# A change to a kernel

A Trainium2 kernel in raw Bass. Each change is traced through the code before it is run; then its result is given, and at the end why.

## The inputs

From the reference program:

~~~python
D_MODEL = 1024
BATCH = 1
SEQ = 256
DEPTH = 2
CHUNK = 128
N_SGU_GROUPS = 8
SGU_WIDTH = D_MODEL
SGU_GROUP = SGU_WIDTH // N_SGU_GROUPS
DIFF_HEAD_DIM = 64
N_DIFF_HEADS = D_MODEL // (2 * DIFF_HEAD_DIM)
DIFF_QK_WIDTH = N_DIFF_HEADS * 2 * DIFF_HEAD_DIM
DIFF_V_WIDTH = N_DIFF_HEADS * 2 * DIFF_HEAD_DIM
Q_BLOCK = 128
ROPE_THETA = 10000.0
N_BRANCH = 2
IN_WIDTH = 2 * SGU_WIDTH + 2 * DIFF_QK_WIDTH + DIFF_V_WIDTH + N_BRANCH * D_MODEL
SPLITS = [SGU_WIDTH, 2 * SGU_WIDTH, 2 * SGU_WIDTH + DIFF_QK_WIDTH,
          2 * SGU_WIDTH + 2 * DIFF_QK_WIDTH,
          2 * SGU_WIDTH + 2 * DIFF_QK_WIDTH + DIFF_V_WIDTH]
D_FF = 2816
ALPHA = (2.0 * DEPTH) ** 0.25
BETA = (8.0 * DEPTH) ** -0.25
LN_EPS = 1e-5
CHUNK_2 = 64
HEAD_DIM = 64
NORM_EPS = 1e-6
D_RWKV = D_MODEL // 2
N_RWKV_HEADS = D_RWKV // HEAD_DIM
D_CONV = D_MODEL // 2
CONV_WIDTH = 31
LORA_DECAY = 64
LORA_ICLR = 64
LORA_GATE = 128
GN_EPS = 1e-5 * HEAD_DIM
CONV_LN_EPS = 1e-5
N_C_LAYERS = DEPTH // 2
def setup_inputs(seed=0):
    out = dict(first_inputs(seed))
    for name, value in second_inputs(seed + 1).items():
        if name != "x":
            out[name + "_2"] = value
    return out
def setup_inputs(seed=0):
    import zlib
    import numpy as np
    out = dict(_drawn_inputs(seed))
    spreads = {}
    factors = {'gate_b': 8.0,
     'sgu_ln_g': 8.0,
     'sgu_ln_b': 8.0,
     'sgu_b': 8.0,
     'diff_ln_g': 8.0,
     'a_lnx_g_2': 4.812,
     'a_lnx_b_2': 3.525,
     'b_ln_g_2': 3.396,
     'b_ln_b_2': 3.613,
     'c_q_norm_g_2': 7.673,
     'c_k_norm_g_2': 8.0}
    for name, (base, spread) in spreads.items():
        noise = np.random.default_rng([zlib.crc32(name.encode()), seed]).standard_normal(out[name].shape)
        drawn = base * np.exp(spread * noise) if base else spread * noise
        out[name] = __import__('jax').numpy.asarray(drawn.astype(out[name].dtype))
    for name, factor in factors.items():
        out[name] = (out[name] * factor).astype(out[name].dtype)
    return out
~~~

## The kernel

This version passes the check below. Parts that the changes do not touch are left out, as marked.

~~~python
import math
from contextlib import ExitStack, contextmanager
import numpy as np
import concourse.bass as bass
import concourse.mybir as mybir
P = 128
T = 256
TB = T // P
D = 1024
KT = D // P
FF = 2816
STEP = 256
STEPS = FF // STEP
DEPTH = 2
HALF = 512
SLOTS = 6
UNIT = 2048
# ... lines 18 to 22 left out
HD = 64
# ... lines 24 to 37 left out
class Counts:
    def __init__(self, engine, held):
        self.engine, self.held, self.loops = engine, held, []
        self.seen = {n: 1 for n in STARTED}
    def so_far(self, name):
        v = self.seen.get(name, 0)
        for i, per_pass in self.loops:
            if per_pass.get(name, 0):
                v = i * per_pass[name] + v
        return v
    def count(self, name, k=1):
        self.seen[name] = self.seen.get(name, 0) + k
    def next(self, name, k=1):
        self.count(name, k)
        return self.so_far(name)
    def hold(self):
        self.engine.sem_inc(self.held, 1)
    @contextmanager
    def loop(self, n, which):
        per_pass = PER_PASS.get(which, {})
        before = dict(self.seen)
# ... lines 59 to 80 left out
def program(nc, a, out):
# ... lines 82 to 93 left out
    wf = [sb(f"wf{s}", [P, UNIT])[:, :] for s in range(4)]
    wh = [sb(f"wh{s}", [P, UNIT], f32r)[:, :] for s in range(4)]
    wl = [sb(f"wl{s}", [P, UNIT], f32r)[:, :] for s in range(4)]
# ... lines 97 to 103 left out
    hTh = [sb("hTh", [P, 2, T], f32r)]
    hTl = [sb("hTl", [P, 2, T], f32r)]
    assert nc.sbuf_base == hT_at + 2 * 4 * 2 * T
    hid = sb("hid", [P, TB, STEP])
    sil = sb("sil", [P, TB, STEP])
    gains = sb("gains", [P, 2, D])
    ident = sb("ident", [P, P])
    mhalf = sb("mhalf", [P, P + 1])
    scale = mhalf[:, P:P + 1]
# ... lines 113 to 116 left out
    ssq = sb("ssq", [P, 4])
    bank = [ctx.enter_context(nc.psum_tensor(f"bank{i}", [P, HALF], f32)) for i in range(8)]
# ... lines 119 to 131 left out
    for s, (f_at, h_at, l_at) in enumerate(((4096, 6144, 8192), (0, 10240, 12288)), 4):
        wf.append(part(f_at, UNIT))
        wh.append(over(f"wh{s}", h_at, UNIT)[:, :])
        wl.append(over(f"wl{s}", l_at, UNIT)[:, :])
    hTh.append(over("hTh1", 2048, 2, T))
    hTl.append(over("hTl1", 2560, 2, T))
# ... lines 138 to 146 left out
    rope1 = hid[:, :, :].rearrange("p b n -> p (b n)")
    rope2 = sil[:, :, :].rearrange("p b n -> p (b n)")
    qh, kh = ([t[:, w, :] for t in (hid, sil)] for w in range(2))
# ... lines 150 to 159 left out
    cs = part(14344, 2, TB, HD)
    tri = part(14600, P)
    lam_t = part(14728, 4, HD)
    lam_c = part(14984, 4)
    laminit = part(14988, DEPTH, 2)
    dgain = part(14992, P)
    negm_f, identb_f = part(15120, P), part(15248, 64)
    negm_wide, identb = negm_f.bitcast(bf16), identb_f.bitcast(bf16)
    negm = negm_wide[:, P:T]
# ... lines 169 to 175 stand in the diff
    new("tr", "xt_hi", "xt_ready", "x_ready", "gen0", "gen1")
    new("var", "rstd", "gains_ld", "dve", "act", "pool")
    new("sgu_ld", "v_ready", "sgw_tr", "sgw_ready", "sgu_mm", "ha_ready")
    new("rope", "rope_tr", "qk_ready")
    new("s_ready0", "s_ready1", "smax", "e_ready", "a_ready", "a_tr", "aT_ready", "o_ready", "o_out")
    new("o_sq", "hb_ready", "gate_on", "m_ready", "lam_e", "lam_s", "qh_ready", "out_st")
    new("sq", "x_new", "done", "head_var", "head_rstd", "c_ld", "sel_ready", "fsq", "fabs", "fln", "cumT_ready", "eT1_tr", "eT1_ready")
    new("mu_ld", "ab_ld", "late_ld", "q_ready", "prev0_ld", "prev1_ld", "lmix", "lora_ready", "lora_tr", "loraT_ready", "ups_mm", "za_ready")
    new("sag_ready", "g_ready", "cum_mm", "exp_ready", "tot_mm", "tot_ready", "kk_ready", "kk_sq", "k_new", "ab_ready", "rk_ready")
    new("cw_tr", "cw_ready", "glu_ready", "glu_tr", "gluT_ready", "conv_done", "convT", "conv_n", "yb_ready", "v_in")
    new("rows_tr", "rows_ready", "gram_mm", "gram_ready", "n_ready", "turned", "z_mm", "zp_ready", "d_mm", "d_ready", "dt_mm", "dt_ready")
    new("w_mm", "w_ready", "u_mm", "u_ready", "s_mm", "state_in", "y_mm", "yc_ready", "yc_sq", "ya_ready")
    new("made", "tap", "tap0", "tap_in", "rk_made", "bonus_done", "post_made")
    SEM = {n: ctx.enter_context(nc.semaphore(n)) for n in names}
# ... lines 190 to 227 left out
    lora_up = hid[:, :, :].rearrange("p b n -> p (b n)")
# ... lines 229 to 241 left out
    N_t, D_t, DT_t, Z_t = ([wf[s][:, g * HALF:(g + 1) * HALF].rearrange("p (a t) -> p a t", a=4) for g in range(4)]
# ... lines 243 to 262 left out
    cumh, cuml = hTh[0][0:FOX, 0, :], hTl[0][0:FOX, 0, :]
# ... lines 264 to 266 left out
    fabs = hid.rearrange("p b n -> p (b n)")[0:FOX, 0:T]
# ... lines 268 to 270 left out
    selr = wh[5][0:FOX, :].rearrange("p (a t) -> p a t", a=FOX)
    fsq = (rope1, rope2)
    @block.sync
    def _(sp):
        c = Counts(sp, SEM["held"])
        def load(s, *pieces):
            sp.wait_ge(SEM[f"lo{s}"], c.so_far(f"lo{s}"))
            c.count(f"lo{s}")
            for dst, src in pieces:
                sp.dma_start(dst, src).then_inc(SEM[f"ld{s}"], 16)
        def rows(w):
            return w.rearrange("(k p) n -> p k n", p=P)
        def up_unit(w1, w3, j, s, h):
            dst = wf[s].rearrange("p (k n) -> p k n", k=4)
            load(s, *((dst[:, :, m * STEP:(m + 1) * STEP],
                       rows(w)[:, 4 * h:4 * h + 4, ds(j * STEP, STEP)]) for m, w in enumerate((w1, w3))))
        def up(w1, w3, j, s):
            for h in range(2):
                up_unit(w1, w3, j, s + h, h)
        def down(w2, j, s=2):
            load(s, (wf[s].rearrange("p (k n) -> p k n", k=2), rows(w2[ds(j * STEP, STEP), :])))
        def half_panel(w, col, s, h):
            load(s, (wf[s].rearrange("p (k n) -> p k n", k=4), rows(w)[:, 4 * h:4 * h + 4, ds(col, HALF)]))
# ... lines 294 to 316 stand in the diff
            panel(w_in, 13 * HALF, 1)
            panel(w_br[0], HALF, 1)
            for p in range(2):
                panel(w_br[1], p * HALF, p)
            sp.wait_ge(SEM["hb_ready"], c.next("hb_ready", TB))
            up_unit(w1[1], w3[1], 0, 4, 0)
            for p in range(2):
                panel(w_out, p * HALF, p)
            up_unit(w1[1], w3[1], 0, 5, 1)
            ffn(w1[1], w3[1], w2[1], True)
        w1, w3, w2 = a["ffn_w_gate_2"], a["ffn_w_up_2"], a["ffn_w_down_2"]
        ffn(w1[0, 0], w3[0, 0], w2[0, 0])
# ... lines 329 to 332 left out
        load(0, (wf[0].rearrange("p (k n) -> p k n", k=KT), rows(wa)[:, :, 2560:2816]))
# ... lines 334 to 342 left out
        sp.wait_ge(SEM["y_mm"], c.next("y_mm", TB))
        ffn(w1[0, 1], w3[0, 1], w2[0, 1])
        ffn(w1[1, 0], w3[1, 0], w2[1, 0])
# ... lines 346 to 349 left out
        load(4, (wf[4][:, 0:KT * FOX].rearrange("p (k n) -> p k n", k=KT), rows(wc)[:, :, 4 * D:4 * D + FOX]))
# ... lines 351 to 354 left out
        sp.wait_ge(SEM["hb_ready"], c.next("hb_ready", 2 * TB))
        ffn(w1[1, 1], w3[1, 1], w2[1, 1])
        for b in range(TB):
            sp.wait_ge(SEM["done"], c.next("done"))
            sp.dma_start(out[0].rearrange("(b p) n -> p b n", p=P)[:, b, :], x[:, b, :]).then_inc(SEM["out_st"], 16)
        sp.wait_ge(SEM["out_st"], c.next("out_st", 16 * TB))
    @block.gpsimd
    def _(pool):
        c = Counts(pool, SEM["held"])
# ... lines 364 to 366 left out
        def power(dst, src, n, got, to):
            pool.wait_ge(SEM[got], c.next(got))
            pool.tensor_tensor(dst, src, mhalf[:, 0:n], ALU.pow).then_inc(SEM[to], 1)
        def norm(b):
            power(rstd[:, b:b + 1], ve[:, b:b + 1], 1, "var", "rstd")
        def pre_norm(b):
            power(rstd[:, b:b + 1], ve[:, b:b + 1], 1, "pre_var", "pre_rstd")
        def new_x():
            pool.wait_ge(SEM["x_ready"], c.next("x_ready", TB))
        def layer_norm(l, i):
# ... lines 377 to 383 stand in the diff
            gb = a["gate_b"][l]
            gains_load(gb[0:1, :], gb[1:2, :])
            pool.wait_ge(SEM["used5"], c.next("used5", 2))
            for dst, src in ((sgu_gb[:, 0, :], bcast_row(a["sgu_ln_g"][l:l + 1, :], D)),
                             (sgu_gb[:, 1, :], bcast_row(a["sgu_ln_b"][l:l + 1, :], D)),
                             (sgu_w, a["sgu_w"][l].rearrange("g t r -> t g r")),
                             (sgu_bT, a["sgu_b"][l].rearrange("g t -> t g")),
                             (part(14728, 256), bcast_row(a["lam"][l:l + 1].rearrange("a k n -> a (k n)"), 256)),
                             (dgain, bcast_row(a["diff_ln_g"][l:l + 1, :], P))):
                pool.dma_start(dst, src).then_inc(SEM["sgu_ld"], 16)
            for b in range(TB):
                norm(b)
# ... lines 396 to 399 left out
            c.count("used5")
# ... lines 401 to 403 left out
            for b in range(TB):
                norm(b)
# ... lines 406 to 410 left out
        def two_norms(l, post, pre_l, pre):
            gains_load(g2[l, post:post + 1, :], g2[pre_l, pre:pre + 1, :])
            for b in range(TB):
                norm(b)
# ... lines 415 to 421 left out
        for dst, src in ((mu_lora, bcast_row(mu[0:1, 1536:1792], LORA)), (mu_k, bcast_row(mu[0:1, RW:2 * RW], RW)),
                         (decay_base, bcast_row(a["a_decay_base_2"], RW))):
            pool.dma_start(dst, src).then_inc(SEM["mu_ld"], 16)
        two_norms(0, 1, 0, 2)
        pool.dma_start(gflat[:, 0:1538], a["c_masks"]).then_inc(SEM["ab_ld"], 16)
        pool.wait_ge(SEM["used5"], c.next("used5", 2))
# ... lines 428 to 430 left out
        for dst, src in ((lora_up[0:64, :], a["a_decay_up_2"][0]),
                         (lora_up[64:128, :], a["a_iclr_up_2"][0])):
            pool.dma_start(dst, src).then_inc(SEM["ab_ld"], 16)
        pool.wait_ge(SEM["pool"], c.next("pool"))
        def shift(dst, src, got):
            pool.wait_ge(SEM["q_ready"], c.next("q_ready"))
            pool.dma_start(dst[1:P, :, :], src[0:P - 1, :, :]).then_inc(SEM[got], 16)
            pool.dma_start(dst[0:1, 1, :], src[P - 1:P, 0, :]).then_inc(SEM[got], 16)
        shift(lora_p, lora_q, "prev0_ld")
        for dst, src in ((gate_up, a["a_gate_up_2"][0]), (k_a, bcast_row(a["a_k_a_2"], RW)),
                         (iclr_base, bcast_row(a["a_iclr_base_2"], RW))):
            pool.dma_start(dst, src).then_inc(SEM["ab_ld"], 16)
        shift(kp, kq, "prev1_ld")
        for dst, src in ((convw_rows[0:31, :], a["b_conv_w_2"][0]), (convw_rows[31:32, :], a["b_conv_b_2"]),
                         (mu_r, bcast_row(mu[0:1, 0:RW], RW))):
            pool.dma_start(dst, src).then_inc(SEM["ab_ld"], 16)
# ... lines 447 to 451 left out
        for dst, src in ((r_k, bcast_row(a["a_r_k_2"].rearrange("o h n -> o (h n)"), RW)),
                         (conv_g, bcast_row(a["b_ln_g_2"], RW)), (conv_b, bcast_row(a["b_ln_b_2"], RW)),
                         (lnx_g, bcast_row(a["a_lnx_g_2"], RW)), (lnx_b, bcast_row(a["a_lnx_b_2"], RW))):
            pool.dma_start(dst, src).then_inc(SEM["late_ld"], 16)
        shift(kp, kq, "prev0_ld")
        shift(kp, kq, "prev1_ld")
        def product(dst, s0, s1, op=ALU.mult):
            pool.tensor_tensor(dst, s0, s1, op).then_inc(SEM["made"], 1)
# ... lines 460 to 481 left out
        for b in range(TB):
            norm(b)
# ... lines 484 to 492 left out
        for dst, src in loads:
            pool.dma_start(dst, src).then_inc(SEM["c_ld"], 16)
# ... lines 495 to 498 left out
        pool.wait_ge(SEM["used5"], c.next("used5", 3))
# ... lines 500 to 508 left out
        for b in range(TB):
            norm(b)
    @block.scalar
    def _(act):
        c = Counts(act, SEM["held"])
        def prep(s, dmas=1):
            act.wait_ge(SEM[f"ld{s}"], c.next(f"ld{s}", 16 * dmas))
            act.wait_ge(SEM[f"used{s}"], c.so_far(f"used{s}"))
            c.count(f"used{s}")
            act.activation(wh[s], wf[s], ACT.Copy).then_inc(SEM[f"hi{s}"], 1)
        def take_x(b, banks=(6, 7)):
            for r in range(2):
                act.wait_ge(SEM["tr"], c.next("tr"))
                act.activation(xTh[:, 4 * r:4 * r + 4, b * P:(b + 1) * P],
                               bank[banks[r]][:, :].rearrange("p (k t) -> p k t", k=4), ACT.Copy).then_inc(SEM["xt_hi"], 1)
        def silu(b, bk):
            act.activation(sil[:, b, :], bank[bk][:, 0:STEP], ACT.Silu).then_inc(SEM["h_silu"], 1)
        def first_up(b, bk):
            act.wait_ge(SEM["up"], c.next("up"))
            silu(b, bk)
        def take_hidden(b, i):
            act.wait_ge(SEM["ht_tr"], c.next("ht_tr"))
            act.activation(hTh[i][:, :, b * P:(b + 1) * P],
                           bank[6][:, :].rearrange("p (k t) -> p k t", k=2)[:, :, b * P:(b + 1) * P], ACT.Copy)\
               .then_inc(SEM["ht_hi"], 1)
        def square_sum(b):
            if b == 0:
                act.wait_ge(SEM["half"], c.next("half"))
            else:
                act.wait_ge(SEM["used3"], c.so_far("used3"))
            for h in range(2):
                act.activation(y[:, b, h * HALF:(h + 1) * HALF], bank[2 * b + h][:, :], ACT.Square,
                               accum_out=ssq[:, 2 * b + h:2 * b + h + 1]).then_inc(SEM["sq"], 1)
        def new_square_sum(b):
# ... lines 543 to 549 stand in the diff
            prep(2)
            if before[1]:
                new_square_sum(1)
            first_up(0, 4)
            take_hidden(0, 1)
            first_up(0, 5)
            take_x(1)
            take_hidden(0, 0)
            act.wait_ge(SEM["used5"], c.so_far("used5"))
            silu(1, 4)
            take_hidden(1, 1)
            prep(0, 2)
            act.wait_ge(SEM["used1"], c.so_far("used1"))
            silu(1, 5)
# ... lines 564 to 569 stand in the diff
                act.wait_ge(SEM["used1"], c.so_far("used1"))
                for b in range(TB):
                    silu(b, 4 + b)
                prep(1, 2)
                act.wait_ge(SEM["ht_tr"], c.next("ht_tr"))
                act.activation(hTh[0][:, :, :], bank[6][:, :].rearrange("p (k t) -> p k t", k=2), ACT.Copy)\
                   .then_inc(SEM["ht_hi"], 1)
                prep(2)
            if after:
                lead, norm = after
                prep(4, lead)
            first_up(0, 4)
            take_hidden(0, 1)
            if after:
                prep(5, lead)
            if not after or norm[0]:
                square_sum(0)
            else:
                c.count("half")
            if after:
                prep(0, lead)
                if norm[1]:
                    new_square_sum(0)
            act.wait_ge(SEM["used1"], c.so_far("used1"))
            silu(1, 5)
            take_hidden(1, 1)
            if after:
                take_x(0, (4, 7))
        def into_mixer(norm):
            if norm[0]:
                square_sum(1)
            prep(1)
            if norm[1]:
                new_square_sum(1)
            prep(2)
            take_x(1)
            prep(3)
        def out_of_mixer(norm):
            if norm[0]:
                square_sum(0)
            else:
                c.count("half")
            prep(0, 2)
            if norm[1]:
                new_square_sum(0)
            take_x(0)
        def evac(s, at, fn):
            act.wait_ge(SEM[f"used{s}"], c.so_far(f"used{s}"))
            for b in range(TB):
                ins = fn(b, bank[2 * b + at][:, :])
            ins.then_inc(SEM[f"gen{at}"], 1)
            c.count(f"gen{at}")
# ... lines 622 to 637 stand in the diff
            evac(5, 1, to_uv(0, 0))
            evac(1, 0, to_uv(0, 1))
            preps(0)
            evac(3, 1, to_uv(1, 0))
            preps(1)
            evac(1, 0, to_uv(1, 1))
            preps(0)
            act.wait_ge(SEM["lam_s"], c.next("lam_s"))
            act.activation(lam_c[:, 0:2], lam_c[:, 0:2], ACT.Exp).then_inc(SEM["lam_e"], 1)
            def take_panel(n):
                for b in range(TB):
                    act.wait_ge(SEM["rope_tr"], c.next("rope_tr"))
                    act.activation(qkT[:, n // 2, 4 * (n % 2):4 * (n % 2) + 4, b * P:(b + 1) * P],
                                   bank[6 + b][:, :].rearrange("p (h t) -> p h t", h=4), ACT.Copy,
# ... lines 652 to 657 left out
            evac(3, 1, lambda b, t: act.activation(val[:, b, 0:HALF], t, ACT.Copy))
            take_panel(3)
            preps(1)
            evac(1, 0, lambda b, t: act.activation(val[:, b, HALF:D], t, ACT.Copy))
# ... lines 662 to 670 left out
            def take_turned():
                act.wait_ge(SEM["a_tr"], c.next("a_tr"))
                act.activation(aT, bank[6][:, 0:384].rearrange("p (k t) -> p k t", k=3), ACT.Copy).then_inc(SEM["aT_ready"], 1)
            def take_output(h):
# ... lines 675 to 680 left out
                act.activation(y[:, :, h * P:(h + 1) * P], bank[7][:, 0:T].rearrange("p (b e) -> p b e", b=TB), ACT.Copy)\
                   .then_inc(SEM["o_out"], 1)
                c.count("o_out")
            for h, s in enumerate((2, 3, 0, 1, 2, 3, 2, 3)):
# ... lines 685 to 688 left out
                if h == 6:
                    take_x(0, (1, 3))
                if h:
                    take_output(h - 1)
            take_x(1, (4, 5))
# ... lines 694 to 701 left out
            take_x(0)
            preps(1)
            take_x(1)
# ... lines 705 to 717 left out
        act.wait_ge(SEM["used5"], c.so_far("used5"))
# ... lines 719 to 731 left out
        act.activation(loraT, bank[4][:, :].rearrange("p (w t) -> p w t", w=2), ACT.Copy).then_inc(SEM["loraT_ready"], 1)
# ... lines 733 to 738 left out
        act.activation(convw, bank[5][:, 0:P].rearrange("p (c j) -> p c j", c=4), ACT.Copy).then_inc(SEM["cw_ready"], 1)
        prep(2)
        def lora_out(b):
# ... lines 742 to 745 left out
            act.activation(g_t[:, b, :], bank[4][:, :], ACT.Copy).then_inc(SEM["g_ready"], 1)
# ... lines 747 to 762 left out
        for b in range(TB):
            act.wait_ge(SEM["glu_tr"], c.next("glu_tr"))
            act.activation(gluT[:, :, CONV - 1 + b * P:CONV - 1 + (b + 1) * P],
                           bank[6 + b][:, :].rearrange("p (c t) -> p c t", c=4), ACT.Copy).then_inc(SEM["gluT_ready"], 1)
# ... lines 767 to 770 left out
        def take_rows(g, w):
            act.wait_ge(SEM["rows_tr"], c.next("rows_tr"))
            q = 2 * (g % 2)
            act.activation(rows_T[g // 2][:, q:q + 2, w:4:2, :],
                           bank[4 + g][:, :].rearrange("p (q w t) -> p q w t", q=2, w=2), ACT.Copy).then_inc(SEM["rows_ready"], 1)
        def copied(dst, g, at, got, to):
            act.wait_ge(SEM[got], c.next(got))
            act.activation(dst[g], bank[at + g % 2][:, :].rearrange("p (a t) -> p a t", a=4), ACT.Copy).then_inc(SEM[to], 1)
        def taken(dst, b, bk, got, to):
            act.wait_ge(SEM[got], c.next(got))
            act.activation(dst[:, b, :], bank[bk][:, :], ACT.Copy).then_inc(SEM[to], 1)
# ... lines 782 to 805 left out
        def silu_conv(b):
            act.wait_ge(SEM["conv_n"], c.next("conv_n"))
            act.activation(y_conv[:, b, :], y_conv[:, b, :], ACT.Silu).then_inc(SEM["yb_ready"], 1)
# ... lines 809 to 825 left out
        def norm_in(s, at, half, squares=fsq):
# ... lines 827 to 831 left out
            for b in range(TB):
                act.activation(squares[b], y[:, b, half * HALF:(half + 1) * HALF], ACT.Square).then_inc(SEM["fsq"], 1)
        def take_heads(w, half, banks=(6, 7)):
# ... lines 835 to 861 left out
        act.wait_ge(SEM["ld4"], c.next("ld4", 16))
        act.wait_ge(SEM["used4"], c.so_far("used4"))
        c.count("used4")
        act.activation(wh[4][:, 0:KT * FOX], wf[4][:, 0:KT * FOX], ACT.Copy).then_inc(SEM["hi4"], 1)
# ... lines 866 to 919 left out
    def _(dve):
        c = Counts(dve, SEM["held"])
        def low(s):
            dve.wait_ge(SEM[f"hi{s}"], c.next(f"hi{s}"))
            c.count(f"used{s}")
            c.count(f"lo{s}")
            dve.tensor_tensor(wl[s], wf[s], wh[s].bitcast(f32), ALU.subtract).then_inc(SEM[f"lo{s}"], 1)
# ... lines 927 to 932 left out
        def take_x(b, banks=(6, 7)):
            for r in range(2):
                dve.wait_ge(SEM["xt_hi"], c.next("xt_hi"))
                at = slice(4 * r, 4 * r + 4), slice(b * P, (b + 1) * P)
                dve.tensor_tensor(xTl[:, at[0], at[1]], bank[banks[r]][:, :].rearrange("p (k t) -> p k t", k=4),
                                  xTh[:, at[0], at[1]].bitcast(f32), ALU.subtract).then_inc(SEM["xt_ready"], 1)
        def gated(b, bk, half):
            dve.wait_ge(SEM["h_silu"], c.next("h_silu"))
            return dve.scalar_tensor_tensor(hid[:, b, :], sil[:, b, :], half, bank[bk][:, STEP:2 * STEP], ALU.mult, ALU.mult)
        def take_hidden(b, i):
            dve.wait_ge(SEM["ht_hi"], c.next("ht_hi"))
            at = slice(b * P, (b + 1) * P)
            dve.tensor_tensor(hTl[i][:, :, at], bank[6][:, :].rearrange("p (k t) -> p k t", k=2)[:, :, at],
                              hTh[i][:, :, at].bitcast(f32), ALU.subtract).then_inc(SEM["ht_ready"], 1)
        def summed(b):
            if b == 0:
                dve.wait_ge(SEM["half"], c.next("half"))
# ... lines 950 to 958 left out
        def normalise(dst, src, gb, b, to):
            settle(dve.scalar_tensor_tensor(src[:, b, :], src[:, b, :], mv[:, b, 0:1], gb[:, 0, :], ALU.subtract, ALU.mult))
            dve.wait_ge(SEM["rstd"], c.next("rstd"))
            dve.scalar_tensor_tensor(dst[:, b, :], src[:, b, :], rstd[:, b:b + 1], gb[:, 1, :], ALU.mult, ALU.add)\
# ... lines 963 to 966 left out
        def pre_var(b):
            dve.wait_ge(SEM["sq"], c.next("sq"))
            dve.tensor_scalar(ve[:, b:b + 1], ssq[:, 2 * b:2 * b + 1], 1.0 / D, RMS_EPS, ALU.mult, ALU.add)\
               .then_inc(SEM["pre_var"], 1)
        def pre(b, gain):
            dve.wait_ge(SEM["pre_rstd"], c.next("pre_rstd"))
            dve.scalar_tensor_tensor(y[:, b, :], x[:, b, :], rstd[:, b:b + 1], gain, ALU.mult, ALU.mult)\
               .then_inc(SEM["x_ready"], 1)
        class LayerNorm:
# ... lines 976 to 987 left out
            def pre_variance(self, b):
                if self.then_rms:
                    pre_var(b)
# ... lines 991 to 993 left out
        class RmsNorm:
            def __init__(self, factor, last=False):
                self.factor, self.last, self.to_rms = factor, last, not last
            def variance(self, b):
                if b == 0:
                    c.count("half")
                dve.wait_ge(SEM["sq"], c.next("sq", 2))
                settle(dve.tensor_tensor(ssq[:, 2 * b:2 * b + 1], ssq[:, 2 * b:2 * b + 1], ssq[:, 2 * b + 1:2 * b + 2], ALU.add))
                dve.tensor_scalar(ve[:, b:b + 1], ssq[:, 2 * b:2 * b + 1], 1.0 / (D * self.factor ** 2),
# ... lines 1003 to 1007 left out
                    at = slice(h * HALF, (h + 1) * HALF)
                    ins = dve.scalar_tensor_tensor(y[:, b, at], bank[2 * b + h][:, :], rstd[:, b:b + 1], gains[:, 0, at],
                                                   ALU.mult, ALU.mult)
                settle(ins)
                dve.tensor_tensor(x[:, b, :], x[:, b, :], y[:, b, :], ALU.add).then_inc(SEM["done" if self.last else "x_new"], 1)
            def pre_variance(self, b):
                if not self.last:
                    pre_var(b)
# ... lines 1016 to 1022 stand in the diff
            if before and before.to_rms:
                low(1)
                before.pre_variance(1)
                gated(0, 4, half).then_inc(SEM["h_ready"], 1)
                before.pre_scaled(1)
            else:
                gated(0, 4, half).then_inc(SEM["h_ready"], 1)
                low(1)
            take_hidden(0, 1)
            low(2)
            gated(0, 5, half).then_inc(SEM["h_ready"], 1)
            take_x(1)
            take_hidden(0, 0)
            gated(1, 4, half).then_inc(SEM["h_ready"], 1)
            take_hidden(1, 1)
            low(0)
            gated(1, 5, half).then_inc(SEM["h_ready"], 1)
# ... lines 1040 to 1045 stand in the diff
                for b in range(TB):
                    ins = gated(b, 4 + b, half)
                ins.then_inc(SEM["h_ready"], 1)
                low(1)
                dve.wait_ge(SEM["ht_hi"], c.next("ht_hi"))
                dve.tensor_tensor(hTl[0][:, :, :], bank[6][:, :].rearrange("p (k t) -> p k t", k=2),
                                  hTh[0][:, :, :].bitcast(f32), ALU.subtract).then_inc(SEM["ht_ready"], 1)
                low(2)
            gated(0, 4, half).then_inc(SEM["h_ready"], 1)
            take_hidden(0, 1)
            if not after.last:
                low(4)
                low(5)
            after.variance(0)
            after.scaled(0)
            after.pre_variance(0)
            gated(1, 5, half).then_inc(SEM["h_ready"], 1)
            after.pre_scaled(0)
            take_hidden(1, 1)
            if not after.last:
                low(0)
                take_x(0, (4, 7))
        def into_mixer(norm):
            norm.variance(1)
            norm.scaled(1)
            low(1)
            norm.pre_variance(1)
            norm.pre_scaled(1)
            low(2)
            take_x(1)
            low(3)
        def out_of_mixer(norm):
            norm.variance(0)
            norm.scaled(0)
            norm.pre_variance(0)
# ... lines 1081 to 1095 stand in the diff
            lows(0)
            c.count("gen1")
            lows(1)
            c.count("gen0")
            lows(0)
            dve.wait_ge(SEM["gen0"], c.so_far("gen0"))
            dve.wait_ge(SEM["gen1"], c.so_far("gen1"))
            dve.wait_ge(SEM["sgu_ld"], c.next("sgu_ld", 16 * 6))
            for b in range(TB):
# ... lines 1105 to 1110 left out
            for n in range(4):
                p, at = n % 2, 1 - n % 2
                dve.wait_ge(SEM[f"used{2 * at + 1}"], c.so_far(f"used{2 * at + 1}"))
                for b in range(TB):
                    src = bank[2 * b + at][:, :].rearrange("p (h m d) -> p h m d", m=2, d=HD // 2)
                    r2 = rope2.rearrange("p (h m d) -> p h m d", m=2, d=HD // 2)
                    cos = cs[:, 0:1, b, :].broadcast_to([P, 8, HD])
                    sin = cs[:, 1:2, b, :].rearrange("p a (m d) -> p a m d", m=2)
# ... lines 1119 to 1132 left out
            settle(dve.tensor_tensor(lam_c[:, 2:3], lam_c[:, 1:2], lam_c[:, 0:1], ALU.subtract))
            settle(dve.tensor_tensor(lam_c[:, 2:3], lam_c[:, 2:3], laminit[:, l, 0:1], ALU.subtract))
            for r in range(2):
                dve.wait_ge(SEM["sgw_tr"], c.next("sgw_tr"))
                dve.tensor_tensor(sgu_wT[:, 4 * r:4 * r + 4, :], bank[4 + r][:, :].rearrange("p (g t) -> p g t", g=4),
                                  tri[:, :].rearrange("p (a t) -> p a t", a=1).broadcast_to([P, 4, P]), ALU.mult)\
# ... lines 1139 to 1239 left out
            norm = LayerNorm(l == DEPTH - 1)
# ... lines 1241 to 1246 left out
        dve.wait_ge(SEM["used5"], c.so_far("used5"))
# ... lines 1248 to 1322 left out
        def masked(dst, bk, mask, got, to):
            dve.wait_ge(SEM[got], c.next(got))
            dve.tensor_tensor(dst, bank[bk][:, :].rearrange("p (a t) -> p a t", a=4), four(mask), ALU.mult).then_inc(SEM[to], 1)
# ... lines 1326 to 1345 left out
        def with_identity(g, behind):
            dve.wait_ge(SEM["gram_ready"], c.so_far("gram_ready") + behind)
            dve.tensor_tensor(N_t[g], N_t[g], four(ident[:, :]), ALU.add).then_inc(SEM["n_ready"], 1)
# ... lines 1349 to 1452 left out
        def half_x(b, r, bk):
            dve.wait_ge(SEM["xt_hi"], c.next("xt_hi"))
            at = slice(4 * r, 4 * r + 4), slice(b * P, (b + 1) * P)
            dve.tensor_tensor(xTl[:, at[0], at[1]], bank[bk][:, :].rearrange("p (k t) -> p k t", k=4),
                              xTh[:, at[0], at[1]].bitcast(f32), ALU.subtract).then_inc(SEM["xt_ready"], 1)
# ... lines 1458 to 1485 left out
        dve.wait_ge(SEM["hi4"], c.next("hi4"))
        c.count("used4")
        at = slice(0, KT * FOX)
        dve.tensor_tensor(wl[4][:, at], wf[4][:, at], wh[4][:, at].bitcast(f32), ALU.subtract).then_inc(SEM["lo4"], 1)
# ... lines 1490 to 1496 left out
        dve.wait_ge(SEM["used4"], c.so_far("used4"))
# ... lines 1498 to 1565 left out
        ffn(full, last, 1.0)
# ... lines 1567 to 1569 left out
    def _(pe):
        c = Counts(pe, SEM["held"])
# ... lines 1572 to 1575 left out
        def tile(s, k, q, b, o):
            r = slice(q * HALF, (q + 1) * HALF)
            t = slice(b * P, (b + 1) * P)
            return three(o, xTh[:, k, t], xTl[:, k, t], wh[s][:, r], wl[s][:, r], k == 0, k == KT - 1)
        def unit(s, h, b, o, tiles=(0, 1, 2, 3)):
            if b == 0 and 0 in tiles:
                pe.wait_ge(SEM[f"lo{s}"], c.next(f"lo{s}"))
            for q in tiles:
                ins = tile(s, 4 * h + q, q, b, o)
            if b == TB - 1 and 3 in tiles:
                ins.then_inc(SEM[f"used{s}"], 1)
            return ins
# ... lines 1588 to 1603 left out
        def x_in():
            pe.wait_ge(SEM["xt_ready"], c.next("xt_ready"))
        def turn(b, src, ready, banks=(6, 7)):
            if ready:
                pe.wait_ge(SEM[ready], c.next(ready))
            for r in range(2):
                for q in range(4):
                    k = 4 * r + q
                    ins = pe.transpose(bank[banks[r]][:, q * P:(q + 1) * P],
                                       src(b, k) if callable(src) else src[:, b, k * P:(k + 1) * P], ident[:, :])
                ins.then_inc(SEM["tr"], 1)
        def hidden(b):
            pe.wait_ge(SEM["h_ready"], c.next("h_ready"))
            for k in range(2):
                ins = pe.transpose(bank[6][:, k * T + b * P:k * T + (b + 1) * P], hid[:, b, k * P:(k + 1) * P], ident[:, :])
            ins.then_inc(SEM["ht_tr"], 1)
        def down(s, i, b, ks, first=False, last=False):
            t = slice(b * P, (b + 1) * P)
            for k in ks:
                for n in range(2):
                    r = slice(k * D + n * HALF, k * D + (n + 1) * HALF)
# ... lines 1625 to 1631 stand in the diff
            ins.then_inc(SEM["up"], 1)
            unit(0, 0, 0, bank[5][:, :])
            hidden(0)
            unit(1, 1, 0, bank[5][:, :]).then_inc(SEM["up"], 1)
            pe.wait_ge(SEM["ht_ready"], c.next("ht_ready"))
            turn(1, src, ready)
            pe.wait_ge(SEM["lo2"], c.next("lo2"))
            down(2, 1, 0, (0, 1), first=True)
            x_in()
            unit(4, 0, 1, bank[4][:, :])
            hidden(0)
            x_in()
            unit(5, 1, 1, bank[4][:, :])
            unit(0, 0, 1, bank[5][:, :])
            hidden(1)
            unit(1, 1, 1, bank[5][:, :])
# ... lines 1648 to 1653 stand in the diff
                pe.wait_ge(SEM["ht_ready"], c.next("ht_ready"))
                pe.wait_ge(SEM["lo2"], c.next("lo2"))
                for b in range(TB):
                    ins = down(2, 0, b, (0, 1))
                ins.then_inc(SEM["used2"], 1)
                pe.wait_ge(SEM["h_ready"], c.next("h_ready"))
                for k in range(2):
                    for b in range(TB):
                        ins = pe.transpose(bank[6][:, k * T + b * P:k * T + (b + 1) * P], hid[:, b, k * P:(k + 1) * P], ident[:, :])
                ins.then_inc(SEM["ht_tr"], 1)
            for h in range(2):
                ins = unit(h, h, 0, bank[4][:, :])
            ins.then_inc(SEM["up"], 1)
            pe.wait_ge(SEM["ht_ready"], c.next("ht_ready"))
            pe.wait_ge(SEM["lo2"], c.next("lo2"))
            down(2, 0, 0, (0,))
            hidden(0)
            down(2, 0, 0, (1,))
            pe.wait_ge(SEM["ht_ready"], c.next("ht_ready"))
            pe.wait_ge(SEM["lo3"], c.next("lo3"))
            down(3, 1, 0, (0, 1), last=True).then_inc(SEM["half"], 1)
            for h in range(2):
                unit(h, h, 1, bank[5][:, :])
            down(2, 0, 1, (0,))
            hidden(1)
            down(2, 0, 1, (1,)).then_inc(SEM["used2"], 1)
            if nxt is not None:
                turn(0, nxt, "x_ready", (4, 7))
            pe.wait_ge(SEM["ht_ready"], c.next("ht_ready"))
            down(3, 1, 1, (0, 1), last=True).then_inc(SEM["used3"], 1)
        def into_mixer(src):
            for h in range(2):
                x_in()
                unit(4 + h, h, 0, bank[1][:, :])
            unit(0, 0, 0, bank[0][:, :])
            unit(1, 1, 0, bank[0][:, :], (0, 1))
            turn(1, src, "x_ready")
            unit(1, 1, 0, bank[0][:, :], (2, 3))
            for h in range(2):
                x_in()
                unit(4 + h, h, 1, bank[3][:, :])
            for h in range(2):
                unit(h, h, 1, bank[2][:, :])
            c.count("gen1")
            c.count("gen0")
        def last_blocks(src):
            for h in range(2):
                unit(h, h, 1, bank[2][:, :])
            unit(2, 0, 1, bank[3][:, :])
            turn(0, src, "x_ready")
            unit(3, 1, 1, bank[3][:, :])
        def turn_panel(n):
            for b in range(TB):
                pe.wait_ge(SEM["rope"], c.next("rope"))
                if 0 < n < 3:
                    pe.wait_ge(SEM["qk_ready"], c.next("qk_ready"))
                for q in range(4):
# ... lines 1711 to 1720 stand in the diff
            for n in range(4):
                panel(1 - n % 2, 1 - n % 2)
                if n:
                    turn_panel(n - 1)
            pe.wait_ge(SEM["sgu_ld"], c.next("sgu_ld", 16 * 6))
            for r in range(2):
                for q in range(4):
                    ins = pe.transpose(bank[4 + r][:, q * P:(q + 1) * P], sgu_w[:, 4 * r + q, :], ident[:, :])
# ... lines 1729 to 1757 left out
            def turn_weights():
                pe.wait_ge(SEM["a_ready"], c.next("a_ready"))
                for j in range(3):
                    ins = pe.transpose(bank[6][:, j * P:(j + 1) * P], a_t[:, j * P:(j + 1) * P], ident[:, :])
# ... lines 1762 to 1770 left out
            def half_panel(p, b):
                for h in range(2):
                    ins = unit(2 * p + h, h, b, bank[2 * b + p][:, :])
# ... lines 1774 to 1786 left out
            unit(3, 1, 0, bank[0][:, :])
            turn(0, u_t, None, (1, 3))
# ... lines 1789 to 1813 left out
            unit(1, 1, 0, bank[0][:, :]).then_inc(SEM["pb"], 1)
# ... lines 1815 to 1830 left out
            ins.then_inc(SEM["half"], 1)
# ... lines 1832 to 2012 left out
        def second_exit(src, ready):
# ... lines 2014 to 2023 left out
            ins.then_inc(SEM["half"], 1)
# ... lines 2025 to 2031 left out
        def turn_heads(half, banks=(6, 7)):
# ... lines 2033 to 2078 left out
        pe.wait_ge(SEM["lo4"], c.next("lo4"))
# ... lines 2080 to 2082 left out
        ins.then_inc(SEM["used4"], 1)
# ... lines 2084 to 2147 left out
        unit(3, 1, 0, bank[0][:, :]).then_inc(SEM["half"], 1)
# ... lines 2149 to 2156 left out
def constants():
# ... lines 2158 to 2167 left out
    before, up_to = r[:, None] < r[None, :], r[:, None] <= r[None, :]
    first = r[:, None] < HD
# ... lines 2170 to 2200 left out
~~~

## The check

Each version is built for the chip and then run in the instruction-level simulator with its race detector on. The run must end, and the outputs must be finite and agree with the reference within bounds. A version can fail by a data race, a semaphore race, a deadlock, NaN or inf, wrong values, a read of memory that it has not written, or a refusal by the build. The simulator fills memory that was never written with NaN and refuses most reads of bytes that still belong to an earlier tile.

## Change 1, to the kernel above

~~~diff
--- before.py
+++ after.py
@@ -169,7 +169,7 @@
     names = []
     def new(*ns):
         names.extend(ns)
-    new("held", "const_ld", "half", "pre_var", "pre_rstd")
+    new("held", "start_ld", "const_ld", "warm", "first_hi", "first_lo", "half", "pre_var", "pre_rstd")
     for s in range(SLOTS):
         new(f"ld{s}", f"hi{s}", f"lo{s}", f"used{s}")
     new("up", "pb", "h_silu", "h_ready", "ht_tr", "ht_hi", "ht_ready")
@@ -294,23 +294,29 @@
         def panel(w, col, pair):
             for h in range(2):
                 half_panel(w, col, 2 * pair + h, h)
-        def ffn(w1, w3, w2, led=False):
+        def ffn(w1, w3, w2, led=False, first=False):
             if not led:
                 up(w1, w3, 0, 4)
             up(w1, w3, 1, 0)
             down(w2, 0)
+            if first:
+                constants_in()
             down(w2, STEPS - 1, 3)
             with c.loop(STEPS - 2, "sp ffn") as j:
                 up(w1, w3, j + 2, 0)
                 down(w2, j + 1)
+        def constants_in():
+            for dst, src in ((mhalf[:, :], a["c_mhalf"]), (cs, a["c_rope"]), (tri, a["c_tri"]), (laminit, a["c_laminit"]),
+                             (negm_f, a["c_negm"]), (identb_f, a["c_identb"])):
+                sp.dma_start(dst, src).then_inc(SEM["const_ld"], 16)
+        sp.dma_start(ident[:, :], a["c_ident"]).then_inc(SEM["start_ld"], 16)
+        sp.dma_start(x[:, :, :], a["x"][0].rearrange("(b p) n -> p b n", p=P)).then_inc(SEM["start_ld"], 16)
         for n in STARTED:
             sp.sem_inc(SEM[n], 1)
-        sp.dma_start(ident[:, :], a["c_ident"]).then_inc(SEM["const_ld"], 16)
-        sp.dma_start(x[:, :, :], a["x"][0].rearrange("(b p) n -> p b n", p=P)).then_inc(SEM["const_ld"], 16)
         for l in range(DEPTH):
             w1, w3, w2 = (a[n][l] for n in ("ffn_w1", "ffn_w3", "ffn_w2"))
             w_in, w_br, w_out = (a[n][l] for n in ("w_in", "w_branch", "w_out"))
-            ffn(w1[0], w3[0], w2[0])
+            ffn(w1[0], w3[0], w2[0], first=l == 0)
             for n, pair in enumerate((2, 0, 1, 0, 1, 0, 1, 0, 1, 0, 1, 0, 1)):
                 panel(w_in, n * HALF, pair)
             panel(w_br[0], 0, 0)
@@ -377,7 +383,8 @@
             gains_load(a["ln_g"][l, i:i + 1, :], a["ln_b"][l, i:i + 1, :])
             for b in range(TB):
                 norm(b)
-        pool.wait_ge(SEM["const_ld"], c.next("const_ld", 16 * 8))
+        pool.memset(ssq[:, 0:1], 0.0).then_inc(SEM["warm"], 1)
+        pool.wait_ge(SEM["const_ld"], c.next("const_ld", 16 * 6))
         for l in range(DEPTH):
             layer_norm(l, 0)
             new_x()
@@ -543,7 +550,7 @@
             act.wait_ge(SEM["x_new"], c.next("x_new"))
             act.activation(y[:, b, :], x[:, b, :], ACT.Square, accum_out=ssq[:, 2 * b:2 * b + 1]).then_inc(SEM["sq"], 1)
         LN, RMS, LN_RMS = (False, False), (True, True), (False, True)
-        def ffn(before, after):
+        def skewed_head(before):
             if before[0]:
                 square_sum(1)
             prep(1, 2)
@@ -564,6 +571,38 @@
             take_hidden(1, 0)
             prep(1, 2)
             prep(2)
+        def first_head():
+            act.wait_ge(SEM["warm"], c.next("warm"))
+            act.activation(ssq[:, 1:2], ssq[:, 0:1], ACT.Silu)
+            take_x(0)
+            act.wait_ge(SEM["ld4"], c.next("ld4", 32))
+            c.count("used4")
+            half = UNIT // 2
+            act.activation(wh[4][:, 0:half], wf[4][:, 0:half], ACT.Copy).then_inc(SEM["first_hi"], 1)
+            act.activation(wh[4][:, half:UNIT], wf[4][:, half:UNIT], ACT.Copy).then_inc(SEM["hi4"], 1)
+            take_x(1, (2, 3))
+            prep(5, 2)
+            prep(0, 2)
+            first_up(0, 4)
+            take_hidden(0, 1)
+            prep(1, 2)
+            act.wait_ge(SEM["used5"], c.so_far("used5"))
+            silu(1, 5)
+            take_hidden(1, 1)
+            prep(2)
+            first_up(0, 4)
+            prep(0, 2)
+            act.wait_ge(SEM["used1"], c.so_far("used1"))
+            silu(1, 5)
+            take_hidden(0, 0)
+            take_hidden(1, 0)
+            prep(1, 2)
+            prep(2)
+        def ffn(before, after):
+            if before:
+                skewed_head(before)
+            else:
+                first_head()
             prep(3)
             with c.loop(STEPS - 3, "act ffn"):
                 prep(0, 2)
@@ -622,16 +661,10 @@
         def preps(pair):
             prep(2 * pair)
             prep(2 * pair + 1)
-        for dst, src in ((mhalf[:, :], a["c_mhalf"]), (cs, a["c_rope"]), (tri, a["c_tri"]), (laminit, a["c_laminit"]),
-                         (negm_f, a["c_negm"]), (identb_f, a["c_identb"])):
-            act.dma_start(dst, src).then_inc(SEM["const_ld"], 16)
-        act.wait_ge(SEM["const_ld"], c.next("const_ld", 16 * 8))
-        prep(4, 2)
-        take_x(0)
-        prep(5, 2)
-        prep(0, 2)
         for l in range(DEPTH):
-            ffn(LN, (1, LN))
+            ffn(LN if l else None, (1, LN))
+            if l == 0:
+                act.wait_ge(SEM["const_ld"], c.next("const_ld", 16 * 6))
             into_mixer(LN)
             def to_uv(i, p):
                 return lambda b, t: act.activation(uv[:, i, b, p * HALF:(p + 1) * HALF], t, ACT.Gelu)
@@ -1016,7 +1049,34 @@
             def pre_scaled(self, b):
                 if not self.last:
                     pre(b, gains[:, 1, :])
-        def ffn(before, after, half):
+        def first_head(half):
+            cols = UNIT // 2
+            take_x(0)
+            dve.wait_ge(SEM["first_hi"], c.next("first_hi"))
+            dve.tensor_tensor(wl[4][:, 0:cols], wf[4][:, 0:cols], wh[4][:, 0:cols].bitcast(f32), ALU.subtract)\
+               .then_inc(SEM["first_lo"], 1)
+            dve.wait_ge(SEM["hi4"], c.next("hi4"))
+            c.count("used4")
+            c.count("lo4")
+            dve.tensor_tensor(wl[4][:, cols:UNIT], wf[4][:, cols:UNIT], wh[4][:, cols:UNIT].bitcast(f32), ALU.subtract)\
+               .then_inc(SEM["lo4"], 1)
+            take_x(1, (2, 3))
+            low(5)
+            low(0)
+            gated(0, 4, half).then_inc(SEM["h_ready"], 1)
+            take_hidden(0, 1)
+            low(1)
+            gated(1, 5, half).then_inc(SEM["h_ready"], 1)
+            take_hidden(1, 1)
+            low(2)
+            gated(0, 4, half).then_inc(SEM["h_ready"], 1)
+            low(0)
+            gated(1, 5, half).then_inc(SEM["h_ready"], 1)
+            take_hidden(0, 0)
+            take_hidden(1, 0)
+            low(1)
+            low(2)
+        def skewed_head(before, half):
             if before:
                 before.variance(1)
                 before.scaled(1)
@@ -1040,6 +1100,11 @@
             take_hidden(1, 0)
             low(1)
             low(2)
+        def ffn(before, after, half, first=False):
+            if first:
+                first_head(half)
+            else:
+                skewed_head(before, half)
             low(3)
             with c.loop(STEPS - 3, "dve ffn"):
                 low(0)
@@ -1081,15 +1146,12 @@
             norm.pre_scaled(0)
             low(0)
             take_x(0)
-        dve.wait_ge(SEM["const_ld"], c.next("const_ld", 16 * 8))
-        low(4)
-        take_x(0)
-        low(5)
-        low(0)
         norm = None
         for l in range(DEPTH):
             ln = LayerNorm()
-            ffn(norm, ln, 0.5)
+            ffn(norm, ln, 0.5, l == 0)
+            if l == 0:
+                dve.wait_ge(SEM["const_ld"], c.next("const_ld", 16 * 6))
             into_mixer(ln)
             c.count("gen1")
             c.count("gen0")
@@ -1625,7 +1687,36 @@
                     ins = three(bank[2 * b + n][:, :], hTh[i][:, k, t], hTl[i][:, k, t], wh[s][:, r], wl[s][:, r],
                                 first and k == 0, last and k == 1)
             return ins
-        def ffn(src, ready, nxt):
+        def first_head():
+            turn(0, x, None)
+            turn(1, x, None, (2, 3))
+            x_in()
+            pe.wait_ge(SEM["first_lo"], c.next("first_lo"))
+            for q in (0, 1):
+                tile(4, q, q, 0, bank[4][:, :])
+            pe.wait_ge(SEM["lo4"], c.next("lo4"))
+            for q in (2, 3):
+                tile(4, q, q, 0, bank[4][:, :])
+            x_in()
+            x_in()
+            unit(4, 0, 1, bank[5][:, :])
+            unit(5, 1, 0, bank[4][:, :]).then_inc(SEM["up"], 1)
+            x_in()
+            unit(5, 1, 1, bank[5][:, :])
+            hidden(0)
+            unit(0, 0, 0, bank[4][:, :])
+            hidden(1)
+            unit(1, 1, 0, bank[4][:, :]).then_inc(SEM["up"], 1)
+            for h in range(2):
+                unit(h, h, 1, bank[5][:, :])
+            pe.wait_ge(SEM["ht_ready"], c.next("ht_ready", 2))
+            pe.wait_ge(SEM["lo2"], c.next("lo2"))
+            down(2, 1, 0, (0, 1), first=True)
+            hidden(0)
+            down(2, 1, 1, (0, 1), first=True).then_inc(SEM["used2"], 1)
+            hidden(1)
+            c.count("ht_ready")
+        def skewed_head(src, ready):
             for h in range(2):
                 x_in()
                 ins = unit(4 + h, h, 0, bank[4][:, :])
@@ -1648,6 +1739,11 @@
             pe.wait_ge(SEM["ht_ready"], c.next("ht_ready", 2))
             down(2, 1, 1, (0, 1), first=True).then_inc(SEM["used2"], 1)
             hidden(1)
+        def ffn(src, ready, nxt):
+            if ready:
+                skewed_head(src, ready)
+            else:
+                first_head()
             with c.loop(STEPS - 3, "pe ffn"):
                 for h in range(2):
                     whole_unit(h, h, [bank[4][:, :], bank[5][:, :]])
@@ -1711,10 +1807,11 @@
                     ins = pe.transpose(bank[6 + b][:, q * P:(q + 1) * P],
                                        y[:, b, (n % 2) * HALF + q * P:(n % 2) * HALF + (q + 1) * P], ident[:, :])
                 ins.then_inc(SEM["rope_tr"], 1)
-        pe.wait_ge(SEM["const_ld"], c.next("const_ld", 16 * 8))
-        turn(0, x, None)
+        pe.wait_ge(SEM["start_ld"], c.next("start_ld", 16 * 2))
         for l in range(DEPTH):
             ffn(x, "x_ready" if l else None, x)
+            if l == 0:
+                pe.wait_ge(SEM["const_ld"], c.next("const_ld", 16 * 6))
             into_mixer(x)
             panel(1, 1)
             panel(0, 0)
~~~

### Trace

1. Hunks in order.
- Semaphores: adds `start_ld`, `warm`, `first_hi`, `first_lo`.
- SP: six constant loads move from ACT into the first `ffn` after `down(w2, 0)` (`const_ld`, 96). `ident` and `x` move to `start_ld` (32), ahead of the `STARTED` increments.
- Pool: `memset(ssq[:, 0:1])` with `warm`; the wait becomes `const_ld` 96.
- ACT: `first_head` writes `ssq[:, 1:2]`, `wh[4]` in halves, `xTh`, `sil`, `hTh`, and reads banks 2, 3, 4, 5, 6, 7. The prelude is removed; the `const_ld` wait follows the first `ffn`.
- DVE: the matching `first_head` (`wl[4]` halves, `xTl`, `hid`, `hTl`); same wait move.
- PE: `first_head` with transposes into banks 6, 7, 2, 3; waits on `start_ld` 32, later `const_ld` 96.

2. Loads. PE waits `start_ld >= 32`, the full count of both DMAs. Pool, ACT, DVE and PE wait 96, the full count of six. Is a constant read during the first `ffn`? The printed readers there use `ident` (`start_ld`), and `mhalf` and `gains` through Pool, behind its wait of 96. DVE reads `x` in `LayerNorm.variance`, after `summed` has waited for `half` or `used3` from PE, which waited on `start_ld`. The constant destinations `part(14344…15312)` lie above the slot 4/5 overlays, which end at 12288+2048 = 14336. Removing the ACT and DVE prelude removes their `const_ld` wait and also `prep/low` 4, 5, 0 and `take_x(0)`; all reappear in `first_head`.

3. Slot counts. Take `lo*` and `used*` as starting at 1 (`STARTED` is left out). SP order: 4, 5, 0, 1, 2, constants, 3, then the loop 0, 1, 2. ACT prepares 4 (`ld4` 32, two DMAs), 5, 0, 1, 2, 0, 1, 2, then 3, the same multiset as prelude plus the old head. DVE does `lo4` by hand and then `low` 5, 0, 1, 2, 0, 1, 2. PE waits `lo4` 2, `lo5` 2, `lo0` 2, `lo1` 2, `lo2` 2. It increments `used4` (`unit(4,0,1)`), `used5`, `used0`, `used1` and `used2` once each. ACT's manual slot 4 keeps `c.count("used4")` and drops only the wait on the initial value; `wh[4]` has no earlier user. Tiles q=0,1 read columns 0:1024, behind `first_lo`. Tiles q=2,3 read 1024:2048, behind `lo4`.

4. x transposes. `tr` 1,2 go to banks 6,7 and `tr` 3,4 to banks 2,3. ACT copies each after its `tr` wait, and DVE subtracts after `xt_hi`, so the two engines never share a bank at once. `xt_ready` 1 covers b0 k0–3 before `tile(4,…,0)`. Two `x_in()` reach 3 (b1 k0–3) before `unit(4,0,1)`, which also covers b0 k4–7 for `unit(5,1,0)`. A fourth reaches 4 before `unit(5,1,1)`. `hidden(0)` overwrites bank 6 and `down` overwrites banks 2,3 only after `xt_ready` 4.

5. Banks 4 and 5. ACT `first_up(0,4)` waits `up` 1 and writes `sil[:,0]`. DVE `gated(0,4)` waits `h_silu` 1 and gives `h_ready` 1. PE `hidden(0)` waits for it, so `unit(0,0,0,bank[4])` follows both reads of bank 4. `silu(1,5)` waits `used5` 2, attached to the last matmul of `unit(5,1,1,bank[5])`. `hidden(1)` waits `h_ready` 2 before `unit(h,h,1,bank[5])`. The second round uses `up` 2 and `used1` 2 with `h_ready` 3 and 4, both waited before the loop reuses the banks.

6. Bank 6, first pair. `hidden(1)` (#2) writes bank 6 with only an `h_ready` 2 wait. Could ACT or DVE still be reading bank 6 for b0? On DVE, `take_hidden(0,1)` precedes `gated(1,5)` in the queue. The Trainium skill ("PSUM — Partial Sum Buffer") states the VectorE queue is strict FIFO, and that read itself waited `ht_hi` 1. So `h_ready` 2 follows both reads. #3 follows the `ht_ready` 2 wait.

7. Bank 6, second pair. #4 `hidden(1)` waits `h_ready` 4 only. Reads of #3's output are ACT `take_hidden(0,0)` and DVE `take_hidden(0,0)`. On DVE the order is `gated(1,5)` (`h_ready` 4), then `take_hidden(0,0)`, so `h_ready` 4 comes before that read. On ACT the order is `silu(1,5)`, then `take_hidden(0,0)`, waiting `ht_tr` 3 only. On PE: #3, then `down(2,1,1,…)`, then #4. No `ht_ready` 3 wait lies between them; `c.count("ht_ready")` only advances the count.

8. Does anything else order #4 against those reads? ACT's read of bank 6 starts after `ht_tr` 3 and after `silu(1,5)` (`h_silu` 4). PE's #4 starts after `h_ready` 4, which depends on `h_silu` 4 and DVE's `gated(1,5)`. Nothing from ACT's `take_hidden(0,0)` reaches PE before #4. The columns differ: #3 writes 0:128 and 256:384, #4 writes 128:256 and 384:512. Both are in bank 6 on all 128 partitions. The Trainium skill ("PSUM — Partial Sum Buffer") states that two engines on one bank × quadrant collide even at disjoint columns. In the old head, DVE's `take_hidden(0,0)` came before `gated(1,4)`, and `ht_ready` +2 was waited before the last `hidden(1)`; the new head has neither. Timing makes overlap plausible: after `h_silu` 4, ACT starts its bank 6 read while DVE runs `low(0)` and `gated`. DVE's own read then follows `gated(1,5)` directly, just as PE is released into #4. This is an unordered PE write against ACT and DVE reads of bank 6.

9. Counts. `ht_ready` on PE is 2, then 3 by count, and the loop waits 4, matching DVE's four increments. Does #4 or a later wait deadlock? ACT `prep(0,2)` needs `used0` 2 from PE `unit(0,0,1)`, which needs only `lo0` 2 and `h_ready` 2. It also needs `ld0`, which needs `lo0` 2 at SP after slot 3's initial wait. `silu(1,5)` needs `used1` 2, issued before PE's `ht_ready` 2 wait. `prep(2)` and `low(2)` precede these on their queues. No cycle forms.

10. `ssq`. Pool's memset precedes ACT's read through `warm`. `Silu(0)` is 0, which is finite. ACT writes `ssq[:,1:2]` with no increment. The later ACT writers `square_sum` and `new_square_sum` come many instructions afterwards, following waits on chains through later ACT increments; in the first `ffn` `LN` skips them. If `summed` uses `ssq`, those lines are left out. Pool on SBUF is legal, and the new operands keep the existing dtypes.

11. `sil` and `hid` reuse. The second `silu(0,4)` waits `up` 2, after PE passed `h_ready` 2. The second `gated(0,4)` follows `up` 2, after #1 and #2 were issued, and DVE's waits on `ht_hi` 1 and 2 imply their completion. The second `gated(1,5)` is covered the same way. `hTh[0]` and `hTl[0]` are first written here, and `hTh[1]` is read after `ht_ready` 2.

12. Weighing. Counts balance, no deadlock appears, and no unwritten memory is read. The one fault is in step 8: the last `hidden(1)` in PE's `first_head` writes bank 6 with nothing ordering it against ACT's and DVE's `take_hidden(0, 0)` reads. The missing order holds on every schedule; the bytes are disjoint, so a report depends on bank-level detection. The forecast is a PSUM bank conflict on bank 6 in the first `ffn`.

Verdict before the run: it fails with a data race (chance of passing: 25 in 100).

### Result

The version failed with a data race.

~~~text
PsumBankConflict: PSUM bank conflict (core 0): Activation READ(bank6) and the earlier PE WRITE(bank6) both use PSUM bank 6, partitions 0-31, and nothing orders them: the earlier instruction is PE instruction #144 and engine Activation is only synchronized with PE instructions through #130.
Prior Instruction I-5677 :  PE Matmult out=[dt.float32@bank6_set+384:[[512, 128], [1, 128]]] in=[dt.float32@ident_set:[[128, 128], [1, 128]], dt.float32@hid_set+384:[[512, 128], [1, 128]]] start_tensor_calc=True stop_tensor_calc=True is_transpose=True tile_size=(128, 128) tile_position=(0, 0)  update:S[ht_tr]++1
Current Instruction I-1162 : ACT Activation wait:S[ht_tr]>=3 out=[dt.float32r@hTh_set:[[512, 128], [256, 2], [1, 128]]] in=[dt.float32@bank6_set:[[512, 128], [256, 2], [1, 128]], 0, 1, 0] func=ActivationFunctionType.Copy  update:S[ht_hi]++1
~~~

## Trying a fix

Steps 7 and 8 found it: PE #144 is the last `hidden(1)` of `first_head`, writing `bank6_set+384` from `hid_set+384`, while Activation's `ht_tr` >= 3 read into `hTh_set` is ordered only through #130. PE must wait for `ht_ready` 3 before that transpose pair.

~~~diff
--- before.py
+++ after.py
@@ -1715,6 +1715,6 @@
             hidden(0)
             down(2, 1, 1, (0, 1), first=True).then_inc(SEM["used2"], 1)
+            pe.wait_ge(SEM["ht_ready"], c.next("ht_ready"))
             hidden(1)
-            c.count("ht_ready")
         def skewed_head(src, ready):
             for h in range(2):
~~~

`ht_ready` 3 comes from DVE's `take_hidden(0, 0)`, which follows ACT's read through `ht_hi` 3, so both reads precede the last `hidden(1)`. The count stays 3 and the loop still waits for 4. Everything that DVE and ACT need from PE first, `up` 2, `used0` 2, `used1` 2 and `ht_tr` 3 among it, is issued earlier by PE, so no cycle forms. The remaining risk is a second fault, in left-out lines or in the moved loads, that the first one hid. Chance of passing: 88 in 100.

The patched version passed the check.

The run confirms that waiting for `ht_ready` 3 ends the conflict, and that no deadlock or second fault remains in the simulator; the patched version was not run on a chip. The patch cures the fault and adds no more order between `hidden(1)` and the reads than needed: it also holds the last `hidden(1)` behind DVE's read, which is of bank 6 too. It gives up the overlap of that `hidden(1)`, and of the PE instructions queued behind it, with the reads of `take_hidden(0, 0)`.

## Why change 1 failed

The rule is about banks. The Trainium skill ("PSUM — Partial Sum Buffer") states it: two engines on one bank × quadrant collide even at disjoint columns, with error 1004 and wrong reads. A chip would be harmed whenever the two overlap in time (not run).

Before the change, in the head of `ffn` that is now `skewed_head`, the last `hidden(1)` stood behind `c.next("ht_ready", 2)`, which there reaches 3 and covers all three earlier read pairs.

The trace in hindsight. Steps 7 and 8 decided it and named the reported pair. The result settles step 12's doubt: the check works by bank, even for disjoint bytes. The patched version's pass bears out that the missing wait was the fault.

Step 8's "the new head has neither" is false. The new head keeps `c.next("ht_ready", 2)` before the last `hidden(1)`, but the wait reaches 2 rather than 3.

Step 9's "needs only `lo0` 2 and `h_ready` 2" is false. `unit(1, 1, 0, bank[4][:, :])` stands earlier on PE and waits `lo1` 2. No cycle results.

Step 2's "all reappear in `first_head`" is false for the `const_ld` wait, which reappears only after the first `ffn`. Step 3 assumed the left-out `STARTED`, steps 2 and 10 rested on left-out lines, and step 8's timing was a guess.

To carry over. When a schedule is reordered so that PE fills parts of one PSUM bank in turns while ACT or DVE drain other parts, compute the semaphore value that each PE write actually waits for, and check that it covers every earlier read of the same bank and quadrant, disjoint columns included. The cover may come through a chain and queue order, as `h_ready` 2 gave it to the first `hidden(1)`. A call that only advances a counter orders nothing.
